# A change to a kernel

A Trainium2 kernel in raw Bass. Each change is traced through the code before it is run; then its result is given, and at the end why.

## The inputs

From the reference program:

~~~python
D_MODEL = 1024
BATCH = 1
SEQ = 256
DEPTH = 4
N_MIXERS = 3
N_A = (DEPTH + 2) // 3
N_B = (DEPTH + 1) // 3
N_C = DEPTH // 3
N_HEADS = 16
HEAD_DIM = D_MODEL // N_HEADS
D_FF = ((8 * D_MODEL // 3 + 127) // 128) * 128
ROPE_THETA = 500000.0
ROT_DIM = HEAD_DIM // 4
Q_BLOCK = 128
EPS = 1e-6
NEG = -1e30
MOBA_BLOCK = 256
MOBA_TOPK = 3
MOBA_Q_CHUNK = 32
MLA_Q_RANK = 384
MLA_KV_RANK = 256
MLA_NOPE = 64
MLA_ROPE = 32
MLA_V = 64
MLA_IN = MLA_Q_RANK + MLA_KV_RANK + MLA_ROPE
DEPTH_2 = 2
H_A = 4
DH_A = 64
W_A = H_A * 2 * DH_A
ROPE_THETA_2 = 10000.0
H_B = 8
N_B_2 = 64
W_B = H_B * N_B_2
R_W = 64
R_A = 64
R_G = 160
RWKV_LN_EPS = 64e-5
H_C = 4
DK_C = 128
DV_C = 128
W_C = H_C * DK_C
HGRN_CHUNK = 32
D_FF_2 = 2816
N_MOD = 9
P_A = 3 * W_A
P_B = 3 * W_B + R_W + R_A + R_G
P_C = 4 * W_C
P_G = 3 * D_MODEL
P_TOTAL = P_A + P_B + P_C + P_G
_drawn_inputs = setup_inputs
def setup_inputs(seed=0):
    out = dict(first_inputs(seed))
    for name, value in second_inputs(seed + 1).items():
        if name != "x":
            out[name + "_2"] = value
    return out
def setup_inputs(seed=0):
    import zlib
    import numpy as np
    out = dict(_drawn_inputs(seed))
    spreads = {}
    factors = {'norm_ffn1': 3.247,
     'norm_ffn2': 3.848,
     'mla_q_norm': 8.0,
     'mla_kv_norm': 8.0,
     'final_norm': 2.759,
     'norm_w_2': 6.021,
     'qk_norm_w_2': 22.105,
     'lambda_qk_2': 5.908,
     'subln_w_2': 200.0,
     'rwkv_w2_2': 4.087,
     'rwkv_a0_2': 8.0,
     'rwkv_k_k_2': 200.0,
     'rwkv_k_a_2': 4.399,
     'rwkv_ln_w_2': 200.0,
     'rwkv_ln_b_2': 200.0,
     'hgrn_lower_bounds_2': 8.0,
     'hgrn_norm_w_2': 37.126}
    for name, (base, spread) in spreads.items():
        noise = np.random.default_rng([zlib.crc32(name.encode()), seed]).standard_normal(out[name].shape)
        drawn = base * np.exp(spread * noise) if base else spread * noise
        out[name] = __import__('jax').numpy.asarray(drawn.astype(out[name].dtype))
    for name, factor in factors.items():
        out[name] = (out[name] * factor).astype(out[name].dtype)
    return out
~~~

## The kernel

This version passes the check below. Parts that the changes do not touch are left out, as marked.

~~~python
import math
from contextlib import ExitStack
import numpy as np
import concourse.bass as bass
from concourse import mybir
F32 = mybir.dt.float32
F32R = mybir.dt.float32r
I32 = mybir.dt.int32
ALU = mybir.AluOpType
ACT = mybir.ActivationFunctionType
AX = mybir.AxisListType
P = 128
D = 1024
KC = D // P
SEQ = 256
NT = SEQ // P
# ... lines 17 to 44 left out
BC = W_B // P
# ... lines 46 to 59 left out
DMA = 16
def rounded(ap):
    return ap.bitcast(F32R)
class Step:
    def __init__(self, s, j=None):
        self.s, self.j = s, j
    def n(self, per=1, add=0):
        fixed = per * self.s + add
        return fixed if self.j is None else fixed + self.j * (2 * per)
    def half(self, per, add=0):
        fixed = per * (self.s // 2) + add
        return fixed if self.j is None else fixed + self.j * per
    def plus(self, k):
        return Step(self.s + k, self.j)
    @property
    def odd(self):
        return self.s % 2
class Events:
    def __init__(self, sem, *names):
        self.sem, self.first, self.order = sem, {}, []
# ... lines 80 to 89 left out
class Counts:
    def __init__(self):
        self.load = 0
        self.ffn = 0
        self.even = 0
        self.odd = 0
# ... lines 96 to 103 left out
        self.lin = 0
# ... lines 105 to 114 left out
    def dmas(self, w, per):
        first = self.first + (self.first + w.s) % 2
        fixed = DMA * (self.landed[w.odd] + per * ((w.s - first) // 2 + 1))
        return fixed if w.j is None else fixed + w.j * (DMA * per)
    def loaded(self, loads, per):
        for w in range(self.first, self.first + loads):
            self.landed[w % 2] += per
        self.load = self.first = self.first + loads
# ... lines 123 to 131 left out
def program(nc, A, out):
    ctx = ExitStack()
    with ctx:
        def sb(name, shape, dt=F32):
            return ctx.enter_context(nc.sbuf_tensor(name, shape, dt))
        def sem(name):
            return ctx.enter_context(nc.semaphore(name))
        bank = [ctx.enter_context(nc.psum_tensor(f"bank{i}", [P, 512], F32)) for i in range(8)]
        proj_ps = bank[0:2]
# ... lines 141 to 146 left out
        wproj = [sb_whole(f"wproj{i}", [P, KC * 512]) for i in range(2)]
        wdown = [sb_whole(f"wdown{i}", [P, 2, D]) for i in range(2)]
        xT = sb_whole("xT", [P, KC, SEQ])
# ... lines 150 to 157 left out
        xg_hi, xg_lo = sb_hybrid("xg_hi", [P, KC, SEQ]), sb_hybrid("xg_lo", [P, KC, SEQ])
        sb_hybrid("hybrid_under_xT", [P, KC, SEQ])
        o_lo = [sb_hybrid(f"o_lo{i}", [P, BC, SEQ]) for i in range(2)]
        last_o_hi = sb_hybrid("o_hi2", [P, BC, SEQ])
        w_out_hi = [sb_hybrid(f"w_out_hi{i}", [P, KC, 512]) for i in range(2)]
        o_lo.append(sb_hybrid("o_lo2", [P, BC, SEQ]))
        sb_hybrid("hybrid_under_gates", [P, GATES_AT - 2 * BC * SEQ - 2 * KC * 512])
        gate_hi, branch_hi = sb_hybrid("gate_hi", [P, KC, 512]), sb_hybrid("branch_hi", [P, BC, 512])
        o_hi = [sb_hybrid(f"o_hi{i}", [P, BC, SEQ]) for i in range(2)] + [last_o_hi]
# ... lines 167 to 169 left out
                                                 F32))
        other_gate_lo = other_gates.enter_context(nc.sbuf_tensor("other_gate_lo", [P, KC * 512], F32))
# ... lines 172 to 178 stand in the diff
            return w_out_hi[b - 12] if b >= 12 else (gate_hi, branch_hi)[b % 2]
        wproj_lo = [sb(f"wproj_lo{i}", [P, KC * 512]) for i in range(2)]
# ... lines 181 to 202 left out
        tok = sb("tok", [P, NT, D])
# ... lines 204 to 250 left out
        modrow = sb("modrow", [P, 3, D])
# ... lines 252 to 259 left out
        gate = sb("gate", [P, NT, 512])
# ... lines 261 to 318 left out
        proj_done = sem("proj_done")
# ... lines 320 to 328 left out
        tr_even, tr_odd = sem("tr_even"), sem("tr_odd")
        ev_even, ev_odd = sem("ev_even"), sem("ev_odd")
# ... lines 331 to 341 left out
        ln_ev = sem("ln_ev")
# ... lines 343 to 366 left out
        inv_copied = Events(sem("inverse_copied"), ("copy", 4 * (LV - 1)))
# ... lines 368 to 383 left out
        hg_in = Events(sem("hgrn_in"), ("in", 1))
        low_d, low_s = sem("low_d"), sem("low_s")
        y_ready = sem("y_ready")
# ... lines 387 to 397 stand in the diff
            return x.rearrange("p c s -> p (c s)").rearrange("p (g h j) -> p g h j", h=2, j=m)
        def shift_places(b, half):
# ... lines 400 to 405 left out
        def _(pool):
# ... lines 407 to 471 left out
            def mod_load(k):
# ... lines 473 to 476 left out
                nc.gpsimd.dma_start(mod_tile[k % 2], src[:, :, block * 256:(block + 1) * 256]
                                    ).then_inc(mod_in[k % 2], DMA)
            def mod_part(i):
                first, last = i * MOD_TILES, (i + 1) * MOD_TILES
                pool.wait_ge(ff_act, 2 * FF_STEPS * i + 4)
                for k in range(first, last):
                    tile = mod_tile[k % 2]
                    pool.wait_ge(mod_in[k % 2], DMA * (k // 2 + 1))
# ... lines 485 to 549 left out
        def _(sp):
            n = Counts()
            def room(st):
                if st.s >= 2:
                    sp.wait_ge(proj_done, st.n(2, -2))
            def ffn(gate, up, down, lead, after=None, small=None):
                def columns(f, w, d, gate=gate, up=up, dst=None, behind_ffn=True):
                    if dst is None:
                        if behind_ffn:
                            sp.wait_ge(rest_read, d.n(1, -1))
                        else:
                            room(w)
                        dst = wproj[w.odd][:, :]
                    dst = dst.rearrange("p (c n) -> p c n", c=KC)
                    for half in range(2):
                        rows = slice(half * BC, (half + 1) * BC)
                        for k, src in enumerate((gate, up)):
                            sp.dma_start(dst[:, rows, k * FFB:(k + 1) * FFB],
                                         src.rearrange("(c p) n -> p c n", p=P)[:, rows, bass.ds(f.n(FFB), FFB)]
                                         ).then_inc(f_in[d.odd][half], DMA)
                def rows(f, d):
                    if d.s >= 2:
                        sp.wait_ge(ff_down, d.n(1, -1))
                    sp.dma_start(wdown[d.odd][:], down.rearrange("(f c p) n -> f p c n", p=P, c=2)[
                        bass.ds(f.n(), 1)].rearrange("f p c n -> (f p) c n")).then_inc(d_in[d.odd], DMA)
# ... lines 575 to 582 left out
                run_steps(sp, FF_STEPS - 1, 2, 0, lambda k, j:
# ... lines 584 to 589 left out
            def heads(w_qkv, pairs=N_PAIRS):
                def load(i, w):
                    room(w)
                    dst = wproj[w.odd][:, 0:KC * 384].rearrange("p (c s n) -> p c s n", c=KC, s=3)
                    src = w_qkv.rearrange("(c p) (s n) -> p c s n", p=P, s=3)
                    for s in range(3):
                        sp.dma_start(dst[:, :, s], src[:, :, s, bass.ds(i.n(P), P)]).then_inc(w_in[w.odd], DMA)
                run_steps(sp, pairs, 0, 0, lambda k, j: load(Step(k, j), Step(n.load + k, j)))
                n.load += pairs
            def heads_mla(w_uq, w_ukv):
                def load(i, w):
                    room(w)
                    buf = wproj[w.odd]
                    sp.dma_start(buf[:, 0:576].rearrange("p (c n) -> p c n", c=3),
                                 w_uq.rearrange("(c p) n -> p c n", p=P)[:, :, bass.ds(i.n(192), 192)]
                                 ).then_inc(w_in[w.odd], DMA)
                    sp.dma_start(buf[:, 576:1088].rearrange("p (c n) -> p c n", c=2),
                                 w_ukv.rearrange("(c p) n -> p c n", p=P)[:, :, bass.ds(i.n(256), 256)]
                                 ).then_inc(w_in[w.odd], DMA)
                run_steps(sp, N_PAIRS, 0, 0, lambda k, j: load(Step(k, j), Step(n.load + k, j)))
                n.load += N_PAIRS
            def linear(w, blocks):
                kc = w.shape[0] // P
                for lo, width in blocks:
                    st = Step(n.load)
                    room(st)
                    dst = wproj[st.odd][:, 0:kc * width].rearrange("p (c n) -> p c n", c=kc)
                    src = w.rearrange("(c p) n -> p c n", p=P)
                    mid = kc // 2
                    for a, b in ((0, mid), (mid, kc)):
                        sp.dma_start(dst[:, a:b], src[:, a:b, lo:lo + width]).then_inc(w_in[st.odd], DMA)
                    n.load += 1
            def gate_block(l, b, w, lo):
                st = Step(n.load)
# ... lines 624 to 632 stand in the diff
                for half in range(2):
                    chunks = slice(half * kc // 2, (half + 1) * kc // 2)
                    sp.dma_start(dst[:, chunks], src[:, chunks, lo:lo + 512]).then_inc(hy_in[hybrid_landed(l, b)[0]][half], DMA)
                n.load += 1
            sp.dma_start(hid[:], A["x"].rearrange("b (t p) d -> p (b t) d", p=P)).then_inc(x_in, DMA)
# ... lines 638 to 641 left out
            def small_loads():
                def row(i, at, vector):
                    rows = vector.shape[0] // P
                    sp.dma_start(vec_row[at:at + rows, i, :],
                                 vector.rearrange("(r f) -> r f", f=P)).then_inc(rest_in, DMA)
                sp.wait_ge(ident_ready, 1)
                for l in range(DEPTH_2):
                    whole = 14 * P
                    row(1 + l, VEC_2["mu"], A["rwkv_mu_2"][l, 0:whole])
                    sp.dma_start(vec_row[VEC_2["mu"] + 14:VEC_2["mu"] + 15, 1 + l, 0:P_B - whole],
                                  A["rwkv_mu_2"][l:l + 1, whole:P_B]).then_inc(rest_in, DMA)
# ... lines 653 to 661 left out
                with nc.allow_non_contiguous_dma("256 positions, once"):
                    sp.dma_start(pos_i[:, :], A["positions_2"].rearrange("b (t p) -> p (b t)", p=P)).then_inc(const_in, DMA)
                sp.dma_start(grow[:, :], A["final_norm"].rearrange("(a d) -> a d", a=1).broadcast_to([P, D])).then_inc(const_in, DMA)
                sp.dma_start(freq[:, :], A["rope_freq"].rearrange("(a d) -> a d", a=1).broadcast_to([P, NROPE])).then_inc(const_in, DMA)
                sp.dma_start(qkw[:].rearrange("p a b c -> p (a b c)"), A["qk_norm_w_2"].rearrange("a b c -> (a b c)").unsqueeze(0)
                              .broadcast_to([P, DEPTH_2 * 2 * DH_A])).then_inc(const_in, DMA)
                sp.dma_start(lqk[:].rearrange("p a b c -> p (a b c)"), A["lambda_qk_2"].rearrange("a b c -> (a b c)").unsqueeze(0)
                              .broadcast_to([P, DEPTH_2 * 4 * DH_A])).then_inc(const_in, DMA)
            for l in range(DEPTH):
# ... lines 671 to 675 left out
                elif l % 3 == 1:
# ... lines 677 to 699 left out
        def _(pe):
            n = Counts()
            def turn(kc):
                for g in range((kc + 1) // 2):
                    if g % 2 == 0:
                        ps, done, copied, k = turn_ps, tr_even, ev_even, n.even
# ... lines 706 to 716 left out
            def turned():
                pe.wait_ge(ev_even, n.even)
                if n.odd:
                    pe.wait_ge(ev_odd, n.odd)
            def turn_x(t, scaled):
# ... lines 722 to 724 left out
                elif n.hidden == 0:
                    pe.wait_ge(x_in, DMA)
# ... lines 727 to 739 left out
            def project(w, t, lhsT, rhs, kc, dmas=2, mid=None, ps=None):
# ... lines 741 to 747 left out
                last.then_inc(proj_done, 1)
# ... lines 749 to 753 left out
            def ffn(scaled, then=None, rows={}, besides=None, sums=MOD_COLS):
                def gate_up(st, w, t, mid=None, entering=False):
# ... lines 756 to 773 left out
                    if t == 0:
# ... lines 775 to 778 left out
                        products("hi", "lo", False, True).then_inc(proj_done, 1)
                    else:
# ... lines 781 to 784 left out
                        products("lo", "hi", False, True).then_inc(proj_done, 1)
# ... lines 786 to 849 left out
            def linear(src, kc, blocks, mid=None):
                turned()
                for lo, width in blocks:
                    w = Step(n.load)
                    rhs = wproj[w.odd][:, 0:kc * width].rearrange("p (c n) -> p c n", c=kc)
                    for t in range(NT):
                        if n.lin:
                            pe.wait_ge(ln_ev, 2 * n.lin - 1 + t)
# ... lines 858 to 860 left out
            def attend(kind, mid=None):
# ... lines 862 to 864 left out
                def project_pair(i, w, t, mid=None):
# ... lines 866 to 868 left out
                    if kind == "mla":
# ... lines 870 to 879 left out
                        last.then_inc(proj_done, 1)
# ... lines 881 to 1049 left out
            def out_proj(kc):
# ... lines 1051 to 1054 left out
                for t in range(NT):
# ... lines 1056 to 1058 left out
                    last.then_inc(proj_done, 1)
# ... lines 1060 to 1072 left out
            def project_f(blocks, banks=proj_ps, free=False):
                for b, (lo, width) in enumerate(blocks):
                    w = Step(n.load)
                    slot = wproj[w.odd][:, 0:KC * width].rearrange("p (c n) -> p c n", c=KC)
                    for half in range(2):
                        if half == 0:
                            pe.wait_ge(w_in[w.odd], n.dmas(w, 2))
                        if not free:
                            pe.wait_ge(ln_ev, 2 * n.lin - 1 + half)
# ... lines 1082 to 1089 left out
                        last.then_inc(proj_done, 1)
# ... lines 1091 to 1119 left out
            def rwkv(l):
# ... lines 1121 to 1156 left out
                pe.wait_ge(ln_ev, 2 * n.lin)
# ... lines 1158 to 1183 left out
                for u in range(4):
                    pe.wait_ge(*rw_v.at(l, "xt", u))
                    if u == 3:
                        pe.wait_ge(ln_ev, 2 * n.lin)
# ... lines 1188 to 1190 left out
                def product_with_inverse(s):
                    i, u = divmod(s, 4)
                    if i:
                        pe.wait_ge(*inv_copied.at(l, "copy", s - 4))
# ... lines 1195 to 1210 left out
                def turn_inverse(s):
                    pe.wait_ge(*rw_v.at(l, "x", s))
                    if s >= 2:
                        pe.wait_ge(*inv_copied.at(l, "copy", s - 2))
# ... lines 1215 to 1226 left out
                for t in range(NT):
# ... lines 1228 to 1244 left out
                    for q in range(8):
                        cols = slice(q * N_B, (q + 1) * N_B)
                        if t == 1 and q % 2 == 0:
                            from_state(proj_ps[t], q // 2, 1)
                        nc.tensor.matmul(proj_ps[t][:, cols], mats(t, q)[:, 1], v_tok[:, t, cols], start=(t == 0),
                                         stop=False)
                        last = nc.tensor.matmul(proj_ps[t][:, cols], mats(t, q)[:, 3], u_neg[:, cols], start=False,
# ... lines 1252 to 1261 left out
            def split_linear(l, b, x, w_x, kc, mid=None):
                w = Step(n.load)
                x_of = dict(zip(("hi", "lo"), x))
                w_of = {"hi": block_hi(b),
                        "lo": raw_and_lo(b, w.odd)[1][:, 0:kc * 512].rearrange("p (c n) -> p c n", c=kc)}
                def products(t, of_x, of_w, start, stop):
                    for c in range(kc):
# ... lines 1269 to 1277 stand in the diff
                                                rounded(w_of[of_w][:, c, :]), start=start and c == 0,
                                                stop=stop and c == kc - 1, skip_group_check=True)
                    return last
                pe.wait_ge(ln_ev, 2 * n.lin - 1)
                products(0, "hi", "hi", True, False)
                products(0, "lo", "hi", False, False)
                products(0, "hi", "lo", False, True).then_inc(proj_done, 1)
                pe.wait_ge(ln_ev, 2 * n.lin)
                products(1, "hi", "lo", True, False).then_inc(hy_read, 1)
                products(1, "hi", "hi", False, False)
                if mid is not None:
                    mid()
                products(1, "lo", "hi", False, True).then_inc(proj_done, 1)
                n.loaded(1, 0)
                n.lin += 1
            def hgrn(l):
                def values(i):
                    pe.wait_ge(*hg_acc.at(l, "acc", i))
                    if i == 0:
                        pe.wait_ge(ln_ev, 2 * n.lin)
                    for t in range(NT):
                        for c in range(BC):
                            cols = slice(c * P, (c + 1) * P)
                            if i < n_lv:
                                last = nc.tensor.matmul(proj_ps[t][:, cols], h_part[i % 2][:, 2 * c + t, :], h_v[:, t, cols],
                                                        start=(i == 0 and c == 0),
                                                        stop=(t == 0 and i == n_lv - 1 and c == BC - 1))
                            elif t == 1:
                                last = nc.tensor.matmul(proj_ps[t][:, cols], h_cross[:, c, :], h_v[:, 0, cols],
# ... lines 1307 to 1312 stand in the diff
                pe.wait_ge(*hg_upd.at(l, "upd"))
                for q in range(8):
                    c, toks = q // 2, slice((q % 2) * P, (q % 2 + 1) * P)
# ... lines 1316 to 1337 left out
            def hybrid(l):
# ... lines 1339 to 1343 left out
                def ready(name, k):
                    return {"hi": [parts_hi.at(l, name, j) for j in range(k)],
                            "lo": [parts_lo.at(l, name, j) for j in range(k)]}
# ... lines 1347 to 1357 stand in the diff
                split_linear(l, 12, (xg_hi, x_lo), ready("y", 4), KC)
                split_linear(l, 13, (xg_hi, x_lo), ready("y", 4), KC, lambda: turn_x(0, True))
            def turn_vectors():
                pe.wait_ge(masks_ready, 1)
                pe.wait_ge(rest_in, REST_DMAS * DMA)
# ... lines 1363 to 1367 left out
            pe.wait_ge(vec_in, VEC_DMAS * DMA)
# ... lines 1369 to 1382 left out
            for l in range(DEPTH_2):
                n.small += SMALL_DMAS * DMA
# ... lines 1385 to 1389 left out
        def _(act):
            n = Counts()
            def square(t, final=False):
                if n.hidden == 0:
                    act.wait_ge(x_in, DMA)
                elif final:
# ... lines 1396 to 1400 left out
            def round_x(t):
                for h in range(2):
# ... lines 1403 to 1405 left out
                    nc.scalar.copy(rounded(x_hi_parts[h][:, :, toks]),
                                   xT[:, BC * h:BC * (h + 1), toks]).then_inc(x_rounded, 1)
            def round_columns(f, w, src=None, parts=range(2)):
                src = wproj[w.odd] if src is None else src
                for half in parts:
                    act.wait_ge(f_in[f.odd][half], f.half(2 * DMA, 2 * DMA))
                    cols = slice(half * BC * 512, (half + 1) * BC * 512)
                    nc.scalar.copy(rounded(wproj_hi[w.odd][:, cols]), src[:, cols]).then_inc(cols_hi, 1)
            def round_rows(f):
                act.wait_ge(d_in[f.odd], f.half(DMA, DMA))
                nc.scalar.copy(rounded(wdown_hi[f.odd][:]), wdown[f.odd][:]).then_inc(rows_rounded, 1)
            def copy_odd(kc, gain=None, bias=None, dst=xT):
                for g in range(1, (kc + 1) // 2, 2):
                    act.wait_ge(tr_odd, n.odd + 1)
                    for c in range(2 * g, min(2 * g + 2, kc)):
                        src = aux_ps[:, (c - 2 * g) * SEQ:(c - 2 * g + 1) * SEQ]
                        if gain is None:
                            last = nc.scalar.copy(dst[:, c, :], src)
                        elif bias is None:
# ... lines 1425 to 1430 left out
            def ffn(scaled, lead, ffn_next, final=False, besides={}):
                def step(k, st, w):
                    if k == FF_STEPS - 1:
                        round_rows(st)
                    for t in range(NT):
                        if k == 0:
                            round_columns(st.plus(1), w.plus(1), parts=[t])
                        act.wait_ge(proj_done, w.n(2, 1 + t))
# ... lines 1439 to 1449 left out
                    nc.scalar.copy(rounded(actT_hi[st.odd][:, :]), turn_ps[:, :]).then_inc(ff_copied, 1)
# ... lines 1451 to 1475 left out
            def attend(kind):
                def evac(i, w, t):
                    act.wait_ge(proj_done, w.n(2, 1 + t))
# ... lines 1479 to 1485 left out
                    else:
                        nc.scalar.copy(pair_qkv(kind, i, n.pair)[:, t, 0:width],
                                       proj_ps[t][:, 0:width]).then_inc(at_ev, 1)
# ... lines 1489 to 1522 left out
                def copy_pt(i, hd):
# ... lines 1524 to 1526 left out
                    nc.scalar.copy(probT[:, hd, :], down_ps[2 + hd][:, 0:384]).then_inc(at_ptc, 1)
# ... lines 1528 to 1582 left out
            def mla():
                for b, (lo, width) in enumerate(MLA_BLOCKS):
                    for t in range(NT):
                        act.wait_ge(proj_done, 2 * n.load + 1 + t)
                        nc.scalar.activation(mla_c[:, t, lo:lo + width], proj_ps[t][:, 0:width], ACT.Copy,
                                             scale=rstd[:, t:t + 1]).then_inc(ln_ev, 1)
# ... lines 1589 to 1600 left out
            def keep(dst, banks, halves):
                for half in halves:
                    act.wait_ge(proj_done, 2 * n.load + 1 + half)
                    nc.scalar.copy(dst[:, half * 512:(half + 1) * 512], banks[half][:, :]).then_inc(ln_ev, 1)
# ... lines 1605 to 1607 left out
            def rwkv(l):
                for b, (lo, width) in enumerate(RWKV_BLOCKS):
                    for half in range(2):
                        act.wait_ge(proj_done, 2 * n.load + 1 + half)
# ... lines 1612 to 1619 left out
                act.wait_ge(ln_ev, 2 * n.lin)
                nc.scalar.activation(rw_xwa[0:64], rw_xwa[0:64], ACT.Tanh)
                nc.scalar.activation(rw_xg1[:], rw_xg1[:], ACT.Sigmoid)
                nc.scalar.activation(rw_xg2[0:32], rw_xg2[0:32], ACT.Sigmoid).then_inc(*rw_act.next("lora_in"))
# ... lines 1624 to 1635 left out
                for half in range(2):
                    last = nc.scalar.activation(rw_t2[:, 2 * half:2 * half + 2].rearrange("p c s -> p (c s)"),
                                                proj_ps[half][:, :], ACT.Sqrt)
                last.then_inc(*rw_act.next("kk_norm"))
                act.wait_ge(*rw_pe.at(l, "vtok"))
                for t in range(NT):
                    last = nc.scalar.copy(v_tok[:, t, :], down_ps[t][:, :])
                last.then_inc(*rw_act.next("vtok_c"))
                keep(modrow[:, 2, :], proj_ps, range(2))
# ... lines 1645 to 1654 left out
                nc.scalar.copy(kb_tok[:, 0], down_ps[2][:, :])
                nc.scalar.copy(kb_tok[:, 1], down_ps[3][:, :]).then_inc(*rw_act.next("kb_c"))
                keep(g_raw, (down_ps[0], aux_ps), range(1, 2))
                y_ps = (proj_ps[0], proj_ps[1], turn_ps, aux_ps)
                for u in range(4):
                    act.wait_ge(*rw_pe.at(l, "x0", u))
                    nc.scalar.copy(inv[u].rearrange("p q n -> p (q n)"), y_ps[u][:, :]).then_inc(*rw_act.next("x0c"))
                for s in range(4 * LV):
                    if 3 <= s < 4 * (LV - 1) + 3:
                        act.wait_ge(*inv_turned.at(l, "turn", s - 3))
                        nc.scalar.copy(inv[(s - 3) % 4].rearrange("p q n -> p (q n)"),
                                       down_ps[2 + (s - 3) % 2][:, :]).then_inc(*inv_copied.next("copy"))
                    act.wait_ge(*rw_y.at(l, "y", s))
                    nc.scalar.copy(y_sb[s % 4].rearrange("p q n -> p (q n)"),
                                   y_ps[s % 4][:, :]).then_inc(*rw_act.next("yc"))
                for t in range(NT):
                    act.wait_ge(*rw_pe.at(l, f"w{t}"))
                    nc.scalar.copy(w_tok, turn_ps[:, :]).then_inc(*rw_act.next(f"wc{t}"))
                    act.wait_ge(*rw_pe.at(l, f"o{t}"))
                    nc.scalar.copy(tok[:, t, 0:W_B], proj_ps[t][:, :]).then_inc(*rw_act.next(f"oc{t}"))
            def round_block(l, b, halves=range(2)):
                st = Step(n.load + b)
                kc = BC if b % 2 and b < 12 else KC
                if 2 < b < 12 and b % 2:
                    act.wait_ge(proj_done, 2 * (n.load + b - 2) + 2)
                for half in halves:
                    which, count = hybrid_landed(l, b)
                    act.wait_ge(hy_in[which][half], count)
                    chunks = slice(half * kc // 2, (half + 1) * kc // 2)
                    src = raw_and_lo(b, st.odd)[0][:, 0:kc * 512].rearrange("p (c n) -> p c n", c=kc)
                    nc.scalar.copy(rounded(block_hi(b)[:, chunks, :]), src[:, chunks, :]).then_inc(hy_hi, 1)
            def hgrn(l):
# ... lines 1687 to 1692 left out
                nc.scalar.activation(hk.rearrange(flat), f_raw, ACT.Sigmoid, scale=-1.0)
# ... lines 1694 to 1700 left out
                for i, m in enumerate(LEVELS + [P]):
# ... lines 1702 to 1704 left out
                    e, f, g = (halves(x, m) for x in (h_e, hf, hs))
                    nc.scalar.activation(e[:, :, 1], f[:, :, 1], ACT.Exp)
# ... lines 1707 to 1712 stand in the diff
                        for half in range(2):
                            chunks = slice(half * BC, (half + 1) * BC)
                            nc.scalar.copy(rounded(xg_hi[:, chunks, :]), xT[:, chunks, :]).then_inc(*parts_hi.next("x"))
                    if i == 2:
                        nc.scalar.copy(rounded(o_hi[0][:]), oT[0][:]).then_inc(*parts_hi.next("o0"))
                    if i == 3:
# ... lines 1719 to 1729 stand in the diff
                copy_odd(BC, lambda c: vec[:, 1 + l, VEC_2["subln"]:VEC_2["subln"] + 1], None, oT[0])
# ... lines 1731 to 1737 stand in the diff
                        nc.scalar.activation(gate[:, t, :], proj_ps[t][:, :], ACT.Sigmoid).then_inc(ln_ev, 1)
                    if b == 0:
                        at = VEC_2["hnorm"]
                        for g, (ps, done, seen) in enumerate(((turn_ps, tr_even, n.even), (aux_ps, tr_odd, n.odd))):
                            act.wait_ge(done, seen + 1)
                            nc.scalar.activation(rounded(o_hi[2][:, 2 * g:2 * g + 2, :]),
                                                 ps[:, :].rearrange("p (c s) -> p c s", c=2), ACT.Copy,
# ... lines 1745 to 1751 stand in the diff
                    ps, done, seen = ((turn_ps, tr_even, n.even), (aux_ps, tr_odd, n.odd))[g % 2]
                    act.wait_ge(done, seen + 1 + g // 2)
                    nc.scalar.copy(rounded(xg_hi[:, 2 * g:2 * g + 2, :]),
                                   ps[:, :].rearrange("p (c s) -> p c s", c=2)).then_inc(*parts_hi.next("y"))
                n.even += 2
                n.odd += 2
                round_block(l, 13)
                n.load += 12
                n.lin += 12
                skip_linear(WO_BLOCKS)
                n.hidden += 1
            def row(i, at, vector):
                rows = vector.shape[0] // P
                act.dma_start(vec_row[at:at + rows, i, :], vector.rearrange("(r f) -> r f", f=P)).then_inc(vec_in, DMA)
            act.wait_ge(ident_ready, 1)
            for s, name in enumerate(("norm_ffn1", "norm_mix", "norm_ffn2")):
                act.dma_start(vec_row[s * DEPTH * KC:(s + 1) * DEPTH * KC, 0, :],
                              A[name].rearrange("l (r f) -> (l r) f", f=P)).then_inc(vec_in, DMA)
# ... lines 1770 to 1772 left out
            row(0, VEC_1["index"], A["token_index"])
# ... lines 1774 to 1805 left out
            def lora_weights(l):
                if l == 0:
                    act.wait_ge(mod_summed, MOD_PARTS)
                for dst, src in ((lora_w[0:R_W, 0, :], A["rwkv_w2_2"][l]), (lora_w[R_W:P, 0, :], A["rwkv_a2_2"][l]),
                                 (lora_w[:, 1, :], A["rwkv_g2_2"][l, 0:P]), (lora_w[0:R_G - P, 2, :], A["rwkv_g2_2"][l, P:R_G])):
                    act.dma_start(dst, src).then_inc(small_in, DMA)
# ... lines 1812 to 1820 left out
            act.dma_start(out.rearrange("b (t p) d -> p (b t) d", p=P), hid[:]).then_inc(out_done, DMA)
            act.wait_ge(out_done, DMA)
        @block.vector
        def _(v):
# ... lines 1825 to 1864 left out
            def early_columns():
                v.wait_ge(proj_done, 2 * n.load)
# ... lines 1867 to 1881 left out
            def copy_even(kc, gain=None, bias=None, dst=xT):
                for g in range(0, (kc + 1) // 2, 2):
                    v.wait_ge(tr_even, n.even + 1)
# ... lines 1885 to 2097 left out
            def add_linear(blocks, then, gated=False):
                for lo, width in blocks:
                    for t in range(NT):
                        v.wait_ge(proj_done, 2 * n.load + 1 + t)
                        piece = hid[:, t, lo:lo + width]
                        if gated:
                            V.tensor_tensor(tok[:, t, lo:lo + width], proj_ps[t][:, 0:width],
                                            modrow[:, 1, lo:lo + width], ALU.mult).then_inc(ln_ev, 1)
                            v.drain()
                            V.tensor_tensor(piece, piece, tok[:, t, lo:lo + width], ALU.add)
                        else:
                            V.tensor_tensor(piece, piece, proj_ps[t][:, 0:width], ALU.add).then_inc(ln_ev, 1)
# ... lines 2110 to 2160 left out
            def take_row(k, half):
                n.rows += 1
                v.wait_ge(rows_made, n.rows)
                V.tensor_copy(modrow[:, k, half * 512:(half + 1) * 512], aux_ps[:, :]).then_inc(rows_taken, 1)
# ... lines 2165 to 2186 left out
            def rwkv(l):
# ... lines 2188 to 2190 left out
                for b, (lo, width) in enumerate(RWKV_BLOCKS):
                    for half in range(2):
# ... lines 2193 to 2199 left out
                        last.then_inc(ln_ev, 1)
# ... lines 2201 to 2293 left out
                v.wait_ge(ln_ev, 2 * (n.lin + 3))
# ... lines 2295 to 2314 left out
            def finish_rwkv(l):
# ... lines 2316 to 2322 left out
                V.tensor_tensor(oT[1][:], oT[1][:], gate[:].rearrange("p t n -> p (t n)")
# ... lines 2324 to 2326 left out
                v.drain()
            def rest_of_block(l, b, halves=range(2)):
                kc = BC if b % 2 and b < 12 else KC
# ... lines 2330 to 2336 stand in the diff
            def hgrn(l):
                n.load += 4
                n.lin += 4
# ... lines 2340 to 2379 left out
                take(n_lv)
                for half in range(2):
                    chunks = slice(half * BC, (half + 1) * BC)
# ... lines 2383 to 2389 stand in the diff
                v.drain()
                V.tensor_reduce(ln_ss[:, 0:8].rearrange("p (t h) -> p t h", t=NT), sq, AX.X, ALU.add)\
                    .then_inc(*hg_ss.next("ss"))
                V.tensor_tensor(o, o, h_g.rearrange("p t (h d) -> p t h d", d=DK_C), ALU.mult)
                v.drain()
# ... lines 2395 to 2406 stand in the diff
                                           vec[:, 1 + l, VEC_2["hnorm"]:VEC_2["hnorm"] + 1],
                                           o_hi[2][:, 2 * g:2 * g + 2, :], ALU.mult,
                                           ALU.subtract).then_inc(*parts_lo.next("o2"))
# ... lines 2410 to 2412 left out
                n.even += 1
                n.odd += 1
            def hybrid(l, then):
# ... lines 2416 to 2419 left out
                for i in range(3):
                    for h, (lo, width) in enumerate(WO_BLOCKS):
                        b = 4 * i + 2 * h
# ... lines 2423 to 2440 stand in the diff
                            rest_of_block(l, b + 3)
                v.drain()
                v.sem_inc(y_ready, 1)
                rest_of_block(l, 12)
                for g in range(4):
                    ps, copied = ((turn_ps, ev_even), (aux_ps, ev_odd))[g % 2]
                    v.wait_ge(*parts_hi.at(l, "y", g))
                    V.tensor_tensor(rounded(x_lo[:, 2 * g:2 * g + 2, :]), ps[:, :].rearrange("p (c s) -> p c s", c=2),
                                    xg_hi[:, 2 * g:2 * g + 2, :], ALU.subtract).then_inc(*parts_lo.next("y"))
                    v.drain()
                    v.sem_inc(copied, 1)
                n.even += 2
                n.odd += 2
                rest_of_block(l, 13)
# ... lines 2455 to 2466 left out
            def positions():
                V.tensor_copy(pos[:, 1, :], pos_i[:, :])
                V.tensor_copy(pos[:, 0, :], vec[:, 0, VEC_1["index"]:VEC_1["index"] + NT])
# ... lines 2470 to 2493 left out
            def terms():
                v.wait_ge(const_in, CONST_DMAS * DMA)
# ... lines 2496 to 2569 left out
HYB = 14
# ... lines 2571 to 2619 left out
~~~

## The check

Each version is built for the chip and then run in the instruction-level simulator with its race detector on. The run must end, and the outputs must be finite and agree with the reference within bounds. A version can fail by a data race, a semaphore race, a deadlock, NaN or inf, wrong values, a read of memory that it has not written, or a refusal by the build. The simulator fills memory that was never written with NaN and refuses most reads of bytes that still belong to an earlier tile.

## Change 1, to the kernel above

~~~diff
--- before.py
+++ after.py
@@ -172,7 +172,7 @@
         other_gates.close()
         other_gate = arena[:, OTHER_GATES_AT:OTHER_GATES_AT + KC * 512]
         def raw_and_lo(b, odd):
-            if b in (2, 6, 10):
+            if b in (4, 8, 10):
                 return other_gate, other_gate_lo
             return wproj[odd], wproj_lo[odd]
         def block_hi(b):
@@ -387,11 +387,15 @@
         hy_hi, hy_lo, hy_read = sem("hybrid_hi"), sem("hybrid_lo"), sem("hybrid_rest_read")
         hy_in = [[sem(f"hybrid_in{which}_{half}") for half in range(2)] for which in range(3)]
         def hybrid_landed(l, b):
-            if b in (2, 6, 10):
-                return 2, DMA * (3 * l + (b - 2) // 4 + 1)
+            if b in (4, 8, 10):
+                return 2, DMA * (3 * l + (4, 8, 10).index(b) + 1)
             if b % 2:
                 return 1, DMA * (HYB // 2 * l + b // 2 + 1)
-            return 0, DMA * (4 * l + b // 4 + 1)
+            return 0, DMA * (4 * l + (0, 2, 6, 12).index(b) + 1)
+        def split_count(l, b):
+            return 2 * ((HYB - 1) * l + b - 1)
+        first_gate_ready = sem("first_gate_ready")
+        first_gate = modrow[:, 0, :].rearrange("p (t n) -> p t n", t=NT)
         parts_hi = Events(sem("parts_hi"), ("x", 2), ("o0", 1), ("o1", 1), ("o2", 2), ("y", 4))
         parts_lo = Events(sem("parts_lo"), ("x", 2), ("o0", 1), ("o1", 1), ("o2", 2), ("y", 4))
         def halves(x, m):
@@ -624,9 +628,12 @@
                 if b < 2:
                     room(st)
                 elif b == 2:
+                    sp.wait_ge(proj_done, 2 * (st.s - 2) + 2)
+                elif b == 4:
                     sp.wait_ge(*hg_o.at(l, "o", n_lv - 1))
                 else:
-                    sp.wait_ge(hy_read, HYB * l + (b - 1 if b % 2 else b - 3))
+                    last_of = {6: 2, 8: 4, 10: 8, 12: 6}
+                    sp.wait_ge(hy_read, (HYB - 1) * l + (b - 2 if b % 2 else last_of[b]))
                 kc = w.shape[0] // P
                 dst = raw_and_lo(b, st.odd)[0][:, 0:kc * 512].rearrange("p (c n) -> p c n", c=kc)
                 src = w.rearrange("(c p) n -> p c n", p=P)
@@ -1269,9 +1276,9 @@
                         if t == 0 and c % (kc // 2) == 0:
                             half = c // (kc // 2)
                             if (of_x, of_w) == ("hi", "hi"):
-                                pe.wait_ge(hy_hi, 2 * (HYB * l + b) + 1 + half)
+                                pe.wait_ge(hy_hi, split_count(l, b) + 1 + half)
                             elif of_w == "lo":
-                                pe.wait_ge(hy_lo, 2 * (HYB * l + b) + 1 + half)
+                                pe.wait_ge(hy_lo, split_count(l, b) + 1 + half)
                         if t == 0 and w_x[of_x] is not None and (of_x, of_w) != ("hi", "lo") and c % (kc // len(w_x[of_x])) == 0:
                             pe.wait_ge(*w_x[of_x][c // (kc // len(w_x[of_x]))])
                         last = nc.tensor.matmul(proj_ps[t][:, :], rounded(x_of[of_x][:, c, t * P:(t + 1) * P]),
@@ -1307,6 +1314,18 @@
                                                         start=False, stop=(c == BC - 1))
                     last.then_inc(*hg_o.next("o"))
                 pe.wait_ge(*rw_act.at(l, "oc1"))
+                w = Step(n.load)
+                which, count = hybrid_landed(l, 0)
+                rhs = wproj[w.odd][:, :].rearrange("p (c n) -> p c n", c=KC)
+                for t in range(NT):
+                    for c in range(KC):
+                        if t == 0 and c % (KC // 2) == 0:
+                            pe.wait_ge(hy_in[which][c // (KC // 2)], count)
+                        last = nc.tensor.matmul(proj_ps[t][:, :], xT[:, c, t * P:(t + 1) * P], rhs[:, c, :],
+                                                start=(c == 0), stop=(c == KC - 1))
+                    last.then_inc(proj_done, 1)
+                n.loaded(1, 0)
+                n.lin += 1
                 pe.wait_ge(*rw_v.at(l, "ln"))
                 turn(BC)
                 pe.wait_ge(*hg_in.at(l, "in"))
@@ -1347,11 +1366,12 @@
                 for i in range(3):
                     for h in range(2):
                         b = 4 * i + 2 * h
-                        split_linear(l, b, (xg_hi, xg_lo), ready("x", 2), KC)
+                        if b:
+                            split_linear(l, b, (xg_hi, xg_lo), ready("x", 2), KC)
+                        split_linear(l, b + 1, (o_hi[i], o_lo[i]), ready(f"o{i}", 2 if i == 2 else 1), BC)
                         if b == 0:
                             pe.wait_ge(*hg_out.at(l, "out"))
                             turn(BC)
-                        split_linear(l, b + 1, (o_hi[i], o_lo[i]), ready(f"o{i}", 2 if i == 2 else 1), BC)
                 pe.wait_ge(y_ready, l + 1)
                 turn(KC)
                 n.hidden += 1
@@ -1707,6 +1727,9 @@
                     nc.scalar.activation(e[:, :, 0], g[:, :, 0], ACT.Exp).then_inc(*hg_ex.next("ex"))
                     if i == 0:
                         act.drain()
+                        for t in range(NT):
+                            act.wait_ge(proj_done, 2 * n.load + 1 + t)
+                            nc.scalar.copy(first_gate[:, t, :], proj_ps[t][:, :]).then_inc(ln_ev, 1)
                         copy_odd(BC, lambda c: vec[:, 1 + l, w + c:w + c + 1],
                                  lambda c: vec[:, 1 + l, b_at + c:b_at + c + 1], oT[1])
                     if i == 1:
@@ -1719,11 +1742,12 @@
                         act.wait_ge(*rw_v.at(l, "out"))
                         nc.scalar.copy(rounded(o_hi[1][:]), oT[1][:]).then_inc(*parts_hi.next("o1"))
                     if i >= 4:
-                        round_block(l, (i - 4) // 2, [i % 2])
+                        round_block(l, 1 + (i - 4) // 2, [i % 2])
                 act.wait_ge(*hg_o.at(l, "o", n_lv))
                 for t in range(NT):
                     last = nc.scalar.copy(tok[:, t, 0:W_C], proj_ps[t][:, :])
                 last.then_inc(*hg_oc.next("oc"))
+                nc.scalar.activation(first_gate, first_gate, ACT.Sigmoid).then_inc(first_gate_ready, 1)
             def hybrid(l):
                 attend("diff")
                 keep(q_raw, proj_ps, range(2))
@@ -1731,7 +1755,7 @@
                 rwkv(l)
                 hgrn(l)
                 for b in range(0, 12, 2):
-                    for t in range(NT):
+                    for t in range(NT if b else 0):
                         if t == 0:
                             act.wait_ge(ln_ev, 2 * (n.lin + b))
                         act.wait_ge(proj_done, 2 * (n.load + b) + 1 + t)
@@ -1745,7 +1769,8 @@
                                                  scale=vec[:, 1 + l, at:at + 1]).then_inc(*parts_hi.next("o2"))
                         n.even += 1
                         n.odd += 1
-                    round_block(l, b + 2)
+                    if b:
+                        round_block(l, b + 2)
                     if b < 10:
                         round_block(l, b + 3)
                 for g in range(4):
@@ -2330,7 +2355,7 @@
                 odd = (n.gates + b) % 2
                 raw, rest = (x[:, 0:kc * 512].rearrange("p (c n) -> p c n", c=kc) for x in raw_and_lo(b, odd))
                 for half in halves:
-                    v.wait_ge(hy_hi, 2 * (HYB * l + b) + 1 + half)
+                    v.wait_ge(hy_hi, split_count(l, b) + 1 + half)
                     chunks = slice(half * kc // 2, (half + 1) * kc // 2)
                     V.tensor_tensor(rounded(rest[:, chunks, :]), raw[:, chunks, :], block_hi(b)[:, chunks, :],
                                     ALU.subtract).then_inc(hy_lo, 1)
@@ -2383,7 +2408,6 @@
                     v.wait_ge(*parts_hi.at(l, "x", half))
                     V.tensor_tensor(rounded(xg_lo[:, chunks, :]), xT[:, chunks, :], xg_hi[:, chunks, :],
                                     ALU.subtract).then_inc(*parts_lo.next("x"))
-                rest_of_block(l, 0, [0])
                 v.wait_ge(*hg_oc.at(l, "oc"))
                 o, sq = (tok[:, :, k * W_C:(k + 1) * W_C].rearrange("p t (h d) -> p t h d", d=DK_C) for k in range(2))
                 V.tensor_tensor(sq, o, o, ALU.mult)
@@ -2395,12 +2419,13 @@
                 v.wait_ge(*hg_rs.at(l, "rs"))
                 V.tensor_tensor(o, o, ln_rs[:, 0:8].rearrange("p (t h) -> p t h", t=NT).unsqueeze(3)
                                 .broadcast_to([P, NT, H_C, DK_C]), ALU.mult).then_inc(*hg_out.next("out"))
-                rest_of_block(l, 0, [1])
                 for k in range(2):
                     v.wait_ge(*parts_hi.at(l, f"o{k}"))
                     V.tensor_tensor(rounded(o_lo[k][:]), oT[k][:], o_hi[k][:], ALU.subtract).then_inc(*parts_lo.next(f"o{k}"))
                     if k == 0:
                         rest_of_block(l, 1)
+                rest_of_block(l, 2)
+            def last_outputs(l):
                 for g, (ps, copied) in enumerate(((turn_ps, ev_even), (aux_ps, ev_odd))):
                     v.wait_ge(*parts_hi.at(l, "o2", g))
                     V.scalar_tensor_tensor(rounded(o_lo[2][:, 2 * g:2 * g + 2, :]), ps[:, :].rearrange("p (c s) -> p c s", c=2),
@@ -2423,18 +2448,23 @@
                         n.load += 1
                         n.lin += 1
                         for t in range(NT):
-                            if t == 0:
+                            if t == 0 and b == 0:
+                                v.wait_ge(first_gate_ready, l + 1)
+                            elif t == 0:
                                 v.wait_ge(ln_ev, 2 * n.lin)
                             v.wait_ge(proj_done, 2 * n.load + 1 + t)
                             sum_at = tok[:, t, lo:lo + width]
                             if i == 0:
-                                V.tensor_tensor(sum_at, proj_ps[t][:, :], gate[:, t, :], ALU.mult).then_inc(ln_ev, 1)
+                                V.tensor_tensor(sum_at, proj_ps[t][:, :], (gate if b else first_gate)[:, t, :],
+                                                ALU.mult).then_inc(ln_ev, 1)
                             else:
                                 V.tensor_tensor(gate[:, t, :], proj_ps[t][:, :], gate[:, t, :], ALU.mult)
                                 v.drain()
                                 V.tensor_tensor(sum_at, sum_at, gate[:, t, :], ALU.add).then_inc(ln_ev, 1)
-                            if b < 10:
+                            if 0 < b < 10:
                                 rest_of_block(l, b + 2, [t])
+                        if b == 0:
+                            last_outputs(l)
                         n.load += 1
                         n.lin += 1
                         if b < 10:
~~~

### Trace

1. The hunks in order.
- `raw_and_lo`: blocks 4, 8 and 10 (were 2, 6, 10) use `other_gate`/`other_gate_lo`; blocks 0, 2, 6 and 12 use `wproj`.
- `hybrid_landed`: counts for `hy_in` follow that split. New `split_count`, `first_gate_ready`, and `first_gate` over `modrow[:, 0, :]`.
- `gate_block` (SP): waits on `proj_done`, `hg_o` and `hy_read`, now 13 per layer.
- `split_linear`: `hy_hi`/`hy_lo` targets use `split_count`.
- PE `hgrn`: a plain fp32 product for block 0 into `proj_ps`, waiting on `hy_in`.
- PE `hybrid`: block 0's split is gone; `turn(BC)` moves after `split_linear(l, 1)`.
- ACT `hgrn`: evacuates block 0 into `first_gate` at i = 0, rounds blocks 1 and 2 at i = 4 to 7, then applies Sigmoid.
- ACT `hybrid`: no evacuation and no `round_block(l, 2)` at b = 0.
- DVE: `rest_of_block` targets change; rests of block 0 are removed, block 2's moves into `hgrn`; `last_outputs` is split off and called after b = 0; block 1 is multiplied by `first_gate`.

2. `hy_in` counts. Semaphore 0 takes blocks 0, 2, 6, 12: 4 per layer, at 16, 32, 48, 64 for l = 0 and 80 for l = 1, block 0. Semaphore 2 takes 4, 8, 10: 16, 32, 48, then 64. Semaphore 1 takes the seven odd blocks. Can two loads on one semaphore overlap? Block 2 is issued after block 0's product, block 6 after `hy_read` 2, block 12 after 6. None overlap.

3. Raw slots. Even blocks share a parity, so block 2 overwrites block 0 in `wproj`. It waits `proj_done >= 2 * (st.s - 2) + 2`, which is both token halves of block 0. Block 6 waits `hy_read` 2, block 8 waits 4, block 10 waits 8 and block 12 waits 6, each the previous tenant of its slot. Odd b waits b - 2: block 3 waits 1, block 13 waits 11. PE's split order is 1, 2, 3, ..., 13, and each increments `hy_read` once, so the count after block b is 13l + b. The read of the low part finishes after DVE has read the raw slot, so the raw bytes are free then.

4. `hy_hi` order on ACT: blocks 1 and 2 in `hgrn`, 3 at b = 0, 4 and 5 at b = 2, ..., 10 and 11 at b = 8, 12 at b = 10, and 13. `split_count` gives 2 * (13l + b - 1): 0 before block 1, 24 before block 13, 26 for the next layer. DVE's `hy_lo` order is 1, 2, 3, 4 by halves, 5, ..., 13. Both agree.

5. Block 0 plain product. `pe.wait_ge(*rw_act.at(l, "oc1"))` frees both `proj_ps` banks from the rwkv copies. Both operands are F32 in SBUF and the output is one 2 KiB bank. ACT evacuates at i = 0, and `values(0)` waits `ln_ev, 2 * n.lin` after `n.lin += 1`, so the banks are not overwritten early. ACT's copy needs only PE's product, which needs `oc1`, already issued by ACT. No cycle there.

6. In-place Sigmoid on `first_gate`. Is it ordered after ACT's own copies? ACT waits `hg_o` n_lv; PE's values waited for those copies' `ln_ev`. Ordered. DVE reads after `first_gate_ready` l + 1. Whether `modrow[:, 0, :]` is live then depends on lines left out.

7. `turn(BC)` moves. Old PE order: split 0, wait `hg_out`, `turn(BC)`, split 1. New order: split 1, wait `hg_out`, `turn(BC)`. What does that turn read? DVE writes the normalized outputs in place through `o`, which is `tok[:, :, k * W_C:(k + 1) * W_C]` with k = 0, so columns 0 to 511 of both token rows, and signals `hg_out` on that write. `turn`'s inner lines are left out, but `turn(BC)` is what follows `pe.wait_ge(*hg_out...)`, and its PSUM results in `turn_ps` and `aux_ps` become `o_hi[2]` scaled by `hnorm`. Its source is therefore those columns of `tok`; `turn(KC)` after `y_ready` likewise turns the sums held in `tok`.

8. Who writes those columns next? DVE in `hybrid` at i = 0, h = 0, b = 0: `sum_at = tok[:, t, lo:lo + width]`, with lo = 0 and width 512. For t = 0 it waits `first_gate_ready`, then `v.wait_ge(proj_done, 2 * n.load + 1 + t)`, and runs `V.tensor_tensor(sum_at, proj_ps[t][:, :], ..., ALU.mult)`. So it overwrites `tok[:, 0, 0:512]`, exactly the bytes of `o` for t = 0.

9. Does anything hold DVE until the turn has read them? `proj_done` for block 1, t = 0 is incremented by `products(0, "hi", "lo", False, True)`, before t = 1's products and before `turn(BC)` is even issued. Formerly the turn preceded split 1 on PE, so the same `proj_done` covered it: the Trainium skill's TensorE page states that matmuls start and complete in program order. Now that order works the other way. `first_gate_ready` comes from ACT after `hg_o`, with no tie to the turn. The waits on the turn's results sit in `last_outputs` (`parts_hi` "o2"), called after both multiplies.

10. Could DVE be late by some other wait? Before the loop it waits `hy_hi` for block 2 in `rest_of_block(l, 2)`, fed by ACT at i = 6 and 7, unrelated to the turn. Lines 2416 to 2419 are left out and could hold a wait for the turn, yet the diff leaves them unchanged and the printed waits show no need for one. For t = 1, `proj_done` comes from split 1's last matmul, just before the turn, again unordered with it.

11. Consequence: DVE writes `tok[:, 0, 0:512]` while PE still has t = 1's products to run and then reads `o` by the turn. The write normally lands first, so `o_hi[2]` would also hold gated sums of branch 0 in place of the hgrn output. The detector sees a PE read and a DVE write of one SBUF range with no semaphore between them.

12. Remaining places. `gate` is written by ACT first at b = 2, after `ln_ev` for block 1. `last_outputs` releases `ev_even`/`ev_odd` after block 1, and PE needs these only in `turn(KC)`. `wproj_lo` for block 3 is rewritten after both `proj_done` of block 1. `branch_hi` is rounded at i = 4 rather than 6; what lies under it in the arena is left out.

13. Weighing. No deadlock appears in the printed counts. The unordered overwrite of `tok[:, t, 0:512]` against `turn(BC)` exists on every schedule; wrong values would follow from it, but the race detector should report it first. The forecast is a data race on `tok`.

Verdict before the run: it fails with a data race (chance of passing: 5 in 100).

### Result

The version failed with a data race.

~~~text
RaceCondition: Single-core race (core 0)
WRITE(tok) without proper synchronization with prior op READ(tok) which is PE instruction #10304, but this WRITE is only synchronized with PE instructions through #10291.
Prior Instruction I-12234 :  PE Matmult wait:S[ev_even]>=4 out=[dt.float32@bank2_set:[[512, 128], [1, 128]]] in=[dt.float32@ident_set:[[128, 128], [1, 128]], dt.float32@tok_set:[[2048, 128], [1, 128]]] start_tensor_calc=True stop_tensor_calc=True is_transpose=True tile_size=(128, 128) tile_position=(0, 0) 
Current Instruction I-23407 : DVE TensorTensor wait:S[proj_done]>=309 out=[dt.float32@tok_set:[[2048, 128], [1, 512]]] in=[dt.float32@bank0_set:[[512, 128], [1, 512]], dt.float32@modrow_set:[[3072, 128], [1, 512]]] op=AluOpType.mult  update:S[ln_ev]++1
~~~

## Trying a fix

Steps 7 to 9 found it. READ(tok) in bank2_set is `turn(BC)`, PE #10304; the WRITE is DVE's block 1 multiply, whose `proj_done` >= 309 covers PE only through #10291. Issuing the turn before `split_linear(l, 1)` puts it under that count again, without a new wait.

~~~diff
--- before.py
+++ after.py
@@ -1369,8 +1369,8 @@
                         if b:
                             split_linear(l, b, (xg_hi, xg_lo), ready("x", 2), KC)
-                        split_linear(l, b + 1, (o_hi[i], o_lo[i]), ready(f"o{i}", 2 if i == 2 else 1), BC)
                         if b == 0:
                             pe.wait_ge(*hg_out.at(l, "out"))
                             turn(BC)
+                        split_linear(l, b + 1, (o_hi[i], o_lo[i]), ready(f"o{i}", 2 if i == 2 else 1), BC)
                 pe.wait_ge(y_ready, l + 1)
                 turn(KC)
~~~

Block 1's `proj_done` increments now follow the turn in PE order, so both multiplies into `tok[:, t, 0:512]` are ordered after its reads. DVE signals `hg_out` without needing block 1, so no cycle appears, and no count changes. The plain product of block 0, `first_gate` and `last_outputs` stay. What remains is a fault hidden behind the first, most likely in the reuse of `modrow[:, 0, :]` or of the arena, whose lines are left out. Chance of passing: 87 in 100.

The patched version passed the check.

The run confirms that turning before block 1's products closes the race and that the check finds no fault behind it; the patched version was not run on a chip. The patch cures the fault. It gives up one move of change 1: block 1's first products no longer run before `hg_out`. Calling `last_outputs(l)` before block 1's multiplies would likely also order them, untested. The plain product, `first_gate` and the later `last_outputs` stay.

## Why change 1 failed

The deciding rule is that a write needs an order after every prior read of its bytes, and of PE's own work an increment carried by a PE matmul covers only that matmul and those before it in PE's queue. In the kernel before the change the turn stood ahead of block 1's products, and DVE also met the "o2" waits in `hgrn` before any sum. The Trainium skill's architecture page calls unsynchronized access to one memory a real hazard, so a chip is exposed; the change was not run on one, so damaged values were not seen.

The trace in hindsight. The forecast of the trace was right. Steps 7 to 10 decided it, finding the turn's read, the `sum_at` write and the `proj_done` that precedes the turn.

Step 11 is false in "The write normally lands first": the message calls the PE read the prior op. The step overlooked DVE work that comes after block 1's low part is ready, namely `o_lo[1]` and `rest_of_block(l, 2)`, which likely delays the multiply while PE goes on. The values it predicts for `o_hi[2]` were therefore a guess, and step 13's "wrong values would follow from it" rests on the same guess.

Step 7 had to infer the turn's source, as `turn`'s inner lines are left out; the message's `tok` operand settles it. Step 10 left the unseen start of DVE's `hybrid` open; the message shows no order there. Step 6's doubt about `modrow` is not what was reported, and the patched version passes with that access.

To carry over. When a reader of a buffer is moved behind an instruction whose semaphore releases the buffer's next writer, check that the writer still waits for an increment that proves the read complete, such as one carried by the read or by a later matmul in its queue (not by a trailing nop), and that waits moved with it still come before the write.
